# A change to a kernel

A Trainium2 kernel in Tile. Each change is traced through the code before it is run; then its result is given, and at the end why.

## The inputs

From the reference program:

~~~python
D_MODEL = 1024
BATCH = 1
SEQ = 2048
DEPTH = 1
DEC_BATCH = 8
DEC_SEQ = 8
PAST_LEN = 2048
PAGE_SIZE = 128
ATTN_WIDTH = D_MODEL // 2
POOL_WIDTH = D_MODEL - ATTN_WIDTH
HEAD_DIM = 64
N_HEADS = ATTN_WIDTH // HEAD_DIM
N_KV_HEADS = 2
GROUP = N_HEADS // N_KV_HEADS
WINDOW = 128
BLOCK = 128
ROPE_THETA = 10000.0
POOL_WINDOWS = (2, 4, 8, 16)
N_POOL_GROUPS = len(POOL_WINDOWS)
POOL_CG = POOL_WIDTH // N_POOL_GROUPS
POOL_BUF = max(POOL_WINDOWS) - 1
D_FF = 4 * D_MODEL
PLE_DIM = 256
EPS = 1e-6
Q_COLS = N_HEADS * HEAD_DIM
KV_COLS = N_KV_HEADS * HEAD_DIM
IN_COLS = Q_COLS + 2 * KV_COLS + POOL_WIDTH
NEG = -1e30
kernel_name = "hymba_pool_swa_sink_decoder_step"
_drawn_inputs = setup_inputs
def setup_inputs(seed: int = 0) -> dict:
    key = jax.random.key(seed)
    ks = jax.random.split(key, 24)
    f32 = jnp.float32
    nrm = lambda k, s: jax.random.normal(k, s, f32)
    gain = lambda k, n: 1.0 + 0.1 * nrm(k, (DEPTH, n))
    return {
        "x_prompt": nrm(ks[0], (BATCH, SEQ, D_MODEL)),
        "x_sample": nrm(ks[1], (DEC_BATCH, DEC_SEQ, D_MODEL)),
        "state_k": nrm(ks[2], (DEPTH, DEC_BATCH, WINDOW, N_KV_HEADS, HEAD_DIM)),
        "state_v": nrm(ks[3], (DEPTH, DEC_BATCH, WINDOW, N_KV_HEADS, HEAD_DIM)),
        "state_pool": nrm(ks[4], (DEPTH, DEC_BATCH, POOL_BUF, POOL_WIDTH)),
        "p_prompt": nrm(ks[5], (DEPTH, BATCH, SEQ, PLE_DIM)),
        "p_sample": nrm(ks[6], (DEPTH, DEC_BATCH, DEC_SEQ, PLE_DIM)),
        "w_in": nrm(ks[7], (DEPTH, D_MODEL, IN_COLS)) * D_MODEL ** -0.5,
        "attn_sinks": 0.5 * nrm(ks[8], (DEPTH, N_HEADS)),
        "pool_w": nrm(ks[9], (DEPTH, N_POOL_GROUPS, POOL_CG, POOL_CG)) * POOL_CG ** -0.5,
        "pool_scale": gain(ks[10], POOL_WIDTH),
        "g_attn_out": gain(ks[11], ATTN_WIDTH),
        "g_pool_out": gain(ks[12], POOL_WIDTH),
        "w_out": nrm(ks[13], (DEPTH, ATTN_WIDTH + POOL_WIDTH, D_MODEL)) * (ATTN_WIDTH + POOL_WIDTH) ** -0.5,
        "g_pre_mix": gain(ks[14], D_MODEL),
        "g_post_mix": gain(ks[15], D_MODEL),
        "g_pre_mlp": gain(ks[16], D_MODEL),
        "g_post_mlp": gain(ks[17], D_MODEL),
        "w_up": nrm(ks[18], (DEPTH, D_MODEL, D_FF)) * D_MODEL ** -0.5,
        "w_down": nrm(ks[19], (DEPTH, D_FF, D_MODEL)) * D_FF ** -0.5,
        "w_ple": nrm(ks[20], (DEPTH, PLE_DIM, D_MODEL)) * PLE_DIM ** -0.5,
        "w_ple_gate": nrm(ks[21], (DEPTH, D_MODEL, D_MODEL)) * D_MODEL ** -0.5,
        "b_ple_gate": 0.01 * nrm(ks[22], (DEPTH, D_MODEL)),
    }
def setup_inputs(seed=0):
    import zlib
    import numpy as np
    out = dict(_drawn_inputs(seed))
    spreads = {}
    factors = {'attn_sinks': 8.0, 'b_ple_gate': 57.55}
    for name, (base, spread) in spreads.items():
        noise = np.random.default_rng([zlib.crc32(name.encode()), seed]).standard_normal(out[name].shape)
        drawn = base * np.exp(spread * noise) if base else spread * noise
        out[name] = __import__('jax').numpy.asarray(drawn.astype(out[name].dtype))
    for name, factor in factors.items():
        out[name] = (out[name] * factor).astype(out[name].dtype)
    return out
~~~

## The kernel

This version passes the check below. Parts that the changes do not touch are left out, as marked.

~~~python
# ... lines 1 to 4 stand in the diff
from concourse import mybir
from concourse._compat import with_exitstack
F32 = mybir.dt.float32
F32R = mybir.dt.float32r
BF16 = mybir.dt.bfloat16
AF = mybir.ActivationFunctionType
ALU = mybir.AluOpType
PSUM = bass.MemoryType.PSUM
P = 128
D = 1024
SEQ = 2048
NDEC = 8
TDEC = 8
NS = NDEC * TDEC
PAST = 2048
WIN = 128
HD = 64
NH = 8
DFF = 4096
INC = 1280
PLE = 256
EPS = 1e-6
NEG = -1e30
NT = SEQ // P
POOL_W = (2, 4, 8, 16)
HALO = 15
# ... lines 31 to 39 stand in the diff
def constant_table():
    c = np.zeros((P, C_COLS), np.float32)
    p = np.arange(P)[:, None]
    j = np.arange(256)[None, :]
    c[:, C_MASK : C_MASK + 256] = np.where((j > p) & (j <= p + P), 0.0, NEG)
    b4, t = p // 32, p % 8
    for q in range(2):
        o = C_SMASK + q * 192
        js = np.arange(P)[None, :]
        c[:, o : o + P] = np.where(js > t, 0.0, NEG)
        jn = np.arange(NS)[None, :]
        ok = (jn // TDEC == q * 4 + b4) & (jn % TDEC <= t)
        c[:, o + P : o + 192] = np.where(ok, 0.0, NEG)
# ... lines 53 to 65 stand in the diff
    return np.concatenate([cos, cos, -sin, sin], axis=1)
@with_exitstack
def trunk(ctx: ExitStack, tc: tile.TileContext, i: dict, o: dict):
    nc = tc.nc
    V, A, G, T, SY = nc.vector, nc.scalar, nc.gpsimd, nc.tensor, nc.sync
# ... lines 71 to 74 left out
    w_in, w_out, w_up, w_down = (i[n][0] for n in ("w_in", "w_out", "w_up", "w_down"))
    w_ple, w_gate = i["w_ple"][0], i["w_ple_gate"][0]
    yp = o["y_prompt"][0]
    ys = o["y_sample"].rearrange("b t d -> (b t) d")
    def xrows(t):
        return xs if t < 0 else xp[t * P : (t + 1) * P]
# ... lines 81 to 96 stand in the diff
        w = sum(tn(t) for t in ts)
        mixd.append(dp.tile([P, 8, w], F32, name=f"mixd{b}"))
        order = [t for t in ts if t >= 0] + [t for t in ts if t < 0]
        off = 0
        for t in order:
            where[t] = (b, off)
            off += tn(t)
    def lo_of(out, full, hi):
        V.tensor_tensor(out=out, in0=full, in1=hi.bitcast(F32), op=ALU.subtract)
    def mm3(ps, lhs, rhs, first, last):
        T.matmul(ps, lhs[0], rhs[0], start=first, stop=False)
        T.matmul(ps, lhs[0], rhs[1], start=False, stop=False)
        T.matmul(ps, lhs[1], rhs[0], start=False, stop=last)
    def rstd_of(pool, ss, n, dim, cols=1):
        r = pool.tile([P, cols], F32, tag="rst", bufs=6, name="rst")
        G.tensor_scalar(out=r[:n], in0=ss, scalar1=1.0 / dim, scalar2=EPS, op0=ALU.mult, op1=ALU.add)
        q = pool.tile([P, cols], F32, tag="rsq", bufs=6, name="rsq")
# ... lines 114 to 151 stand in the diff
            V.tensor_tensor(out=pr, in0=pr, in1=raw[:, 512:1024].rearrange("p (g d) -> p g d", g=4), op=ALU.mult)
            A.copy(out=pw[:, 0], in_=pr)
            lo_of(pw[:, 1], pr, pw[:, 0])
        vps = []
        for r in range(3):
            vp = ca.tile([P, 2, 2, 192], F32R, name=f"vp{r}")
            G.memset(vp.bitcast(F32), 0.0)
            vps.append(vp)
# ... lines 160 to 189 stand in the diff
                        (wi[k][:, 0, c0 : c0 + cw], wi[k][:, 1, c0 : c0 + cw]),
# ... lines 191 to 262 stand in the diff
                sm = over.pool.tile([P, 4], F32, tag="sm", bufs=2, name="sm")
                for h2 in range(2):
                    sc = scp.tile([P, 2, 256], F32, tag="sc", name="sc")
                    for e in range(2):
# ... lines 267 to 290 left out
                es = over.pool.tile([P, 4], F32, tag="es", bufs=2, name="es")
                V.tensor_tensor(out=es, in0=nm, in1=sinkb[:, g * 4 : g * 4 + 4], op=ALU.add)
                A.activation(out=es, in_=es, func=AF.Exp)
                V.tensor_tensor(out=es, in0=es, in1=sm, op=ALU.add)
# ... lines 295 to 300 stand in the diff
                        T.transpose(ps[:, hh % 2, hh // 2, :], pr[:, hh, kb * P : (kb + 1) * P], ident)
                    pt = over.pool.tile([P, 2, 2, 2 * P], F32R, tag="pt", bufs=3, name="pt")
# ... lines 303 to 308 stand in the diff
                        vs = slice(64 - 64 * e, 192 - 64 * e)
                        mm3(
                            ov,
                            (vp[:, g, 0, vs], vp[:, g, 1, vs]),
                            (pt[:, 0, e], pt[:, 1, e]),
# ... lines 314 to 319 stand in the diff
            n = tn(t)
            nb, w = (NDEC, TDEC) if t < 0 else (1, P)
# ... lines 322 to 330 stand in the diff
                V.tensor_copy(ux[:, :, :, :HALO], ps[:, :, :ns].rearrange("p g (b j) -> p g b j", b=nb))
            elif t == 0:
                V.memset(ux[:, :, :, :HALO], 0.0)
            else:
                V.tensor_copy(ux[:, :, :, :HALO], state["ux"][:, :, :, P : P + HALO])
            ps = tr.tile([P, 4, P], F32, tag="tr", name="tru")
            for g in range(4):
                T.transpose(ps[:, g, :n], u[:n, g * P : (g + 1) * P], ident[:n, :n])
# ... lines 339 to 374 stand in the diff
            A.copy(out=mix[:, 4:8, :n], in_=pq[:, :, :n])
            A.activation(out=sq[:, 4:8, :n], in_=pq[:, :, :n], func=AF.Square)
        def finish(t, mix, sq):
            n = tn(t)
# ... lines 379 to 384 stand in the diff
            ss = pa.tile([P, 2], F32, tag="ss2", bufs=2, name="ss2")
            V.tensor_scalar(out=ss[:n], in0=ps[:n], scalar1=1.0 / 512, scalar2=EPS, op0=ALU.mult, op1=ALU.add)
# ... lines 387 to 406 stand in the diff
            V.tensor_copy(q2[:n], qr[:n].rearrange("p (g h) d -> p h g d", g=2))
            for hh in range(4):
                T.transpose(ps[:, hh * n : (hh + 1) * n], q2[:n, hh].rearrange("p g d -> p (g d)"), ident[:n, :n])
            T.transpose(ps[:, 4 * n : 5 * n], kr[:n].rearrange("p g d -> p (g d)"), ident[:n, :n])
            for hh in range(4):
# ... lines 412 to 417 stand in the diff
                gr = slice(g * 64, g * 64 + 64)
                sc = scp.tile([P, 2, 192], F32, tag="sc", name="scs")
                for q in range(2):
                    for b4 in range(4):
# ... lines 422 to 429 left out
                    T.matmul(
                        sc[:, q, P:],
                        qT[gr, q * 4 : q * 4 + 4].rearrange("p b h t -> p (b h t)"),
                        kn[gr, :],
# ... lines 434 to 439 stand in the diff
                for q in range(2):
                    V.tensor_tensor_reduce(
                        out=pr[:, q],
                        in0=sc[:, q],
                        in1=ct[:, C_SMASK + q * 192 : C_SMASK + (q + 1) * 192],
# ... lines 445 to 450 left out
                    A.activation(out=pr[:, q], in_=pr[:, q], func=AF.Exp, scale=-1.0, bias=nm[:, q : q + 1], accum_out=sm[:, q : q + 1])
                es = sp.tile([P, 2], F32, tag="ess", bufs=2, name="ess")
                A.activation(out=es, in_=nm, func=AF.Exp, bias=ssink[:, g : g + 1])
                V.tensor_tensor(out=es, in0=es, in1=sm, op=ALU.add)
# ... lines 455 to 466 stand in the diff
                for e in range(2):
                    er = slice(e * 64, e * 64 + 64)
                    pv = ptn[:n, g].rearrange("p q (b h e t) -> p e h (q b) t", b=4, h=2, e=2)[:, e]
                    T.matmul(po[er, 2 * g : 2 * g + 2].rearrange("p c b t -> p c (b t)"), vr[:n, gc], pv, start=True, stop=False)
                    for b in range(NDEC):
                        pb = pts[:, g, b // 4].rearrange("p (b h e t) -> p e b h t", b=4, h=2, e=2)[:, e, b % 4]
                        T.matmul(po[er, 2 * g : 2 * g + 2, b, :], sv[:, b, gc], pb, start=False, stop=b == NDEC - 1)
            pf = po.rearrange("p c b t -> p c (b t)")
            A.copy(out=mix[:, 0:4, :n], in_=pf)
# ... lines 476 to 516 stand in the diff
            else:
                for k, g in enumerate(gains):
                    A.mul(out=w[:, 0, k], in_=raw[:, k], mul=g)
                    V.scalar_tensor_tensor(
                        out=w[:, 1, k], in0=raw[:, k], scalar=g, in1=w[:, 0, k].bitcast(F32), op0=ALU.mult, op1=ALU.subtract
# ... lines 522 to 528 stand in the diff
            A.activation(out=junk[:n], in_=src, func=AF.Square, accum_out=ss[:n])
            return rstd_of(pb, ss[:n], n, D)
        def transposed(src, n, dst):
            for j in range(2):
                ps = trb.tile([P, 4, P], F32, tag="tr", name="trx")
                for c in range(4):
                    T.transpose(ps[:, c, :n], src[:n, (4 * j + c) * P : (4 * j + c + 1) * P], ident[:n, :n])
                d, off = dst[j]
                A.copy(out=d[:, 0, :, off : off + n], in_=ps[:, :, :n])
                lo_of(d[:, 1, :, off : off + n], ps[:, :, :n], d[:, 0, :, off : off + n])
        for b, ts in enumerate(BLOCKS):
            order = [t for t in ts if t >= 0] + [t for t in ts if t < 0]
            halves = [order[:3], order[3:]]
            wid = [sum(tn(t) for t in h) for h in halves]
            at = {}
            for h, tl in enumerate(halves):
                off = 0
                for t in tl:
# ... lines 547 to 573 stand in the diff
                    if nh == 0:
                        zs[t] = pb.tile([P, D], F32, tag="z", bufs=6, name="z")
                    pab = [acc.tile([P, 512], F32, tag="acc", name="pab") for _ in range(2)]
                    for cg in range(2):
# ... lines 578 to 591 left out
                    if nh == 1:
# ... lines 593 to 595 left out
                        rs = sumsq(z[:n], n)
                        V.scalar_tensor_tensor(out=z[:n], in0=z[:n], scalar=rs[:n], in1=bc["g_post_mix"][:n], op0=ALU.mult, op1=ALU.mult)
                        V.tensor_tensor(out=xt[:n], in0=xt[:n], in1=z[:n], op=ALU.add)
                        G.dma_start(x1d[:n, order.index(t)], xt[:n])
                        rs = sumsq(xt[:n], n)
                        hx = z
                        V.scalar_tensor_tensor(out=hx[:n], in0=xt[:n], scalar=rs[:n], in1=bc["g_pre_mlp"][:n], op0=ALU.mult, op1=ALU.mult)
                        for cg in range(2):
                            if hf[h][cg] is None:
                                hf[h][cg] = act_tile(wid[h])
                        transposed(hx, n, [(hf[h][0], off), (hf[h][1], off)])
# ... lines 607 to 625 stand in the diff
                    h, off = at[t]
                    if g == 0:
                        zs[t] = pb.tile([P, D], F32, tag="z", bufs=6, name="z")
                    for nh in range(2):
                        ns = slice(nh * 512, nh * 512 + 512)
                        ps = acc.tile([P, 512], F32, tag="acc", name="dn")
# ... lines 632 to 645 left out
            for t in order:
                n = tn(t)
                h, off = at[t]
# ... lines 649 to 651 left out
                rs = sumsq(z[:n], n)
                V.scalar_tensor_tensor(out=z[:n], in0=z[:n], scalar=rs[:n], in1=bc["g_post_mlp"][:n], op0=ALU.mult, op1=ALU.mult)
# ... lines 654 to 660 left out
                pt = pb.tile([P, PLE], F32, tag="pt", bufs=2, name="pt")
                SY.dma_start(pt[:n], psm if t < 0 else pp[t * P : (t + 1) * P])
                ps = trb.tile([P, 2, P], F32, tag="tr", name="trp")
# ... lines 664 to 667 left out
            for nh in range(2):
                ns = slice(nh * 512, nh * 512 + 512)
                wg = [wunit([2, 512], w_gate[u * 256 : (u + 1) * 256, ns].rearrange("(k p) f -> p k f", p=P)) for u in range(4)]
                wp = wunit([2, 512], w_ple[:, ns].rearrange("(k p) f -> p k f", p=P))
                for t in order:
                    n = tn(t)
                    h, off = at[t]
                    pg = acc.tile([P, 512], F32, tag="acc", name="pg")
# ... lines 676 to 685 left out
                    pl = acc.tile([P, 512], F32, tag="acc", name="pl")
# ... lines 687 to 695 left out
                    V.tensor_tensor(out=y[:n], in0=pg[:n], in1=bc["b_ple_gate"][:n, ns], op=ALU.add)
# ... lines 697 to 716 left out
def kernel(**inputs):
# ... lines 718 to 723 left out
    arrays, ins, outs = {}, {}, {}
    for n, a in given.items():
        arrays[f"in_{n}_dram"] = a
# ... lines 727 to 733 stand in the diff
~~~

## The check

Each version is built for the chip and then run in the instruction-level simulator with its race detector on. The run must end, and the outputs must be finite and agree with the reference within bounds. A version can fail by a data race, a semaphore race, a deadlock, NaN or inf, wrong values, a read of memory that it has not written, or a refusal by the build. The simulator fills memory that was never written with NaN and refuses most reads of bytes that still belong to an earlier tile. Tile gives a tile its slot at its first write; tiles of one tag take their slots in the order in which the code first writes them, while other ready work may be reordered; a deadlock over slots is found when the kernel is built. The race detector takes semaphore waits and drains, with what follows from them, as order. Queue order serves between TensorE's matmuls and transposes, except in the row-tile case below; on another engine it does not order a compute instruction's write after an earlier compute instruction's read, whatever the distance. It also counts as data races, when nothing orders them, two engines on one PSUM bank and 32-partition quadrant, reads included; two matmuls from different row tiles of one tiling mode into one bank and quadrant; and two Pool instructions in which different Q7 cores both read or both write the same 16 partitions, the cores being counted from each operand's start partition. A wait on an engine's compute instruction covers its earlier compute instructions. Most reads of SBUF or PSUM bytes last written under another tensor's name are refused, padding included.

## Change 1, to the kernel above

~~~diff
--- before.py
+++ after.py
@@ -1,4 +1,5 @@
 from contextlib import ExitStack
+from itertools import zip_longest
 import numpy as np
 import concourse.bass as bass
 import concourse.tile as tile
@@ -31,9 +32,10 @@
 C_MASK = 0
 C_SMASK = 256
 C_ICNT = C_SMASK + 2 * 192
-C_ONE = C_ICNT + 64
-C_HOT = C_ONE + 2
+C_HOT = C_ICNT + 64
 C_COLS = C_HOT + 4
+ORDER = "f f a f p f f p a a f f f f l l f f f a f p a f f f f p f a"
+ORDER0 = "f a p f f a a a p a f p f a f a a f f f"
 BLOCKS = [[-1, 0, 1, 2, 3, 4], [5, 6, 7, 8, 9], [10, 11, 12, 13, 14, 15]]
 def tn(t):
     return NS if t < 0 else P
@@ -53,13 +55,11 @@
     for g, w in enumerate(POOL_W):
         cnt = np.minimum(np.arange(16) + 1, w).astype(np.float32)
         c[:, C_ICNT + g * 16 : C_ICNT + (g + 1) * 16] = np.float32(1.0) / cnt
-    c[:, C_ONE] = 1.0
-    c[:, C_ONE + 1] = -0.5
     c[np.arange(P), C_HOT + (np.arange(P) // TDEC) % 4] = 1.0
     return c
 def rope_table():
     half = HD // 2
-    inv = (np.float32(10000.0) ** (-np.arange(half, dtype=np.float32) / np.float32(half))).astype(np.float32)
+    inv = (10000.0 ** (-np.arange(half) / half)).astype(np.float32)
     pos = np.concatenate([np.arange(SEQ), np.tile(PAST + np.arange(TDEC), NDEC)]).astype(np.float32)
     ang = (pos[:, None] * inv[None, :]).astype(np.float32)
     cos, sin = np.cos(ang).astype(np.float32), np.sin(ang).astype(np.float32)
@@ -81,16 +81,18 @@
     cp = ctx.enter_context(tc.tile_pool(name="cp", bufs=1))
     dp = ctx.enter_context(tc.tile_pool(name="dp", bufs=1, space=bass.MemoryType.DRAM))
     ct = cp.tile([P, C_COLS], F32, name="ct")
-    SY.dma_start(ct, i["consts"])
     ident = cp.tile([P, P], F32, name="ident")
     G.memset(ident, 0.0)
     G.affine_select(out=ident, in_=ident, compare_op=ALU.not_equal, fill=1.0, base=0, pattern=[[-1, P]], channel_multiplier=1)
     identr = cp.tile([P, P], F32R, name="identr")
     V.tensor_copy(identr, ident)
     rap = cp.tile([P, NT + 1, 2], F32, name="rap")
-    gout = cp.tile([P, 8], F32, name="gout")
-    ones = ct[:, C_ONE : C_ONE + 1]
-    mhalf = ct[:, C_ONE + 1 : C_ONE + 2]
+    gains = cp.tile([P, 16], F32, name="gains")
+    gpre, gout = gains[:, 0:8], gains[:, 8:16]
+    small = cp.tile([P, 8], F32, name="small")
+    ones, mhalf = small[:, 0:1], small[:, 1:2]
+    G.memset(ones, 1.0)
+    G.memset(mhalf, -0.5)
     mixd = []
     where = {}
     for b, ts in enumerate(BLOCKS):
@@ -114,38 +116,46 @@
         G.tensor_tensor(out=q[:n], in0=r[:n], in1=mhalf[:n].to_broadcast([n, cols]) if cols > 1 else mhalf[:n], op=ALU.pow)
         return q
     with ExitStack() as sa:
+        wp = sa.enter_context(tc.tile_pool(name="wp", bufs=1))
+        fp = sa.enter_context(tc.tile_pool(name="fp", bufs=2))
         ca = sa.enter_context(tc.tile_pool(name="ca", bufs=1))
         pa = sa.enter_context(tc.tile_pool(name="pa", bufs=2))
-        tr = sa.enter_context(tc.tile_pool(name="tr", bufs=2, space=PSUM))
         mmp = sa.enter_context(tc.tile_pool(name="mmp", bufs=2, space=PSUM))
         scp = sa.enter_context(tc.tile_pool(name="scp", bufs=2, space=PSUM))
+        tr = sa.enter_context(tc.tile_pool(name="tr", bufs=2, space=PSUM))
         op = sa.enter_context(tc.tile_pool(name="op", bufs=2, space=PSUM))
-        gpre = ca.tile([P, D], F32, name="gpre")
-        SY.dma_start(gpre, i["g_pre_mix"].to_broadcast([P, D]))
+        graw = pa.tile([16, P], F32, tag="u", bufs=2, name="graw", padded_shape=[16, 512])
+        SY.dma_start(graw[0:8], i["g_pre_mix"][0].rearrange("(k p) -> k p", p=P))
+        SY.dma_start(graw[8:12], i["g_attn_out"][0].rearrange("(k p) -> k p", p=P))
+        SY.dma_start(graw[12:16], i["g_pool_out"][0].rearrange("(k p) -> k p", p=P))
+        gps = tr.tile([P, 16], F32, tag="tr", name="gps", padded_shape=[P, 512])
+        T.transpose(gps, graw, ident[:16, :16])
+        V.tensor_copy(gains, gps)
         sinkb = ca.tile([P, NH], F32, name="sinkb")
-        SY.dma_start(sinkb, i["attn_sinks"].to_broadcast([P, NH]))
         nsink = ca.tile([P, NH], F32, name="nsink")
-        V.tensor_scalar_mul(nsink, sinkb, -1.0)
-        hot = ca.tile([P, 2, 4], F32, name="hot")
-        V.tensor_tensor(
-            out=hot,
-            in0=sinkb.rearrange("p (g h) -> p g h", g=2),
-            in1=ct[:, C_HOT : C_HOT + 4].unsqueeze(1).to_broadcast([P, 2, 4]),
-            op=ALU.mult,
-        )
-        ssink = ca.tile([P, 2], F32, name="ssink")
-        V.tensor_reduce(out=ssink, in_=hot, axis=mybir.AxisListType.X, op=ALU.add)
-        nssink = ca.tile([P, 2], F32, name="nssink")
-        V.tensor_scalar_mul(nssink, ssink, -1.0)
-        wi = [ca.tile([P, 2, INC], F32R, name=f"wi{k}") for k in range(8)]
+        ssink, nssink = small[:, 2:4], small[:, 4:6]
+        def load_sinks():
+            SY.dma_start(sinkb, i["attn_sinks"].to_broadcast([P, NH]))
+            V.tensor_scalar_mul(nsink, sinkb, -1.0)
+            hot = pa.tile([P, 2, 4], F32, tag="u", bufs=2, name="hot", padded_shape=[P, 2, 256])
+            V.tensor_tensor(
+                out=hot,
+                in0=sinkb.rearrange("p (g h) -> p g h", g=2),
+                in1=ct[:, C_HOT : C_HOT + 4].unsqueeze(1).to_broadcast([P, 2, 4]),
+                op=ALU.mult,
+            )
+            V.tensor_reduce(out=ssink, in_=hot, axis=mybir.AxisListType.X, op=ALU.add)
+            V.tensor_scalar_mul(nssink, ssink, -1.0)
+        wi = [wp.tile([P, 2, INC], F32R, name=f"wi{k}") for k in range(8)]
         pw = ca.tile([P, 2, 4, P], F32R, name="pw")
         def load_w_in(k):
-            raw = over.pool.tile([P, INC], F32, tag="raw", bufs=2, name="raw")
+            raw = over.pool.tile([P, INC], F32, tag="raw", bufs=4, name="raw")
             SY.dma_start(raw, w_in[k * P : (k + 1) * P, :])
-            A.copy(out=wi[k][:, 0], in_=raw)
-            lo_of(wi[k][:, 1], raw, wi[k][:, 0])
+            g = gpre[:, k : k + 1]
+            A.mul(out=wi[k][:, 0], in_=raw, mul=g)
+            V.scalar_tensor_tensor(out=wi[k][:, 1], in0=raw, scalar=g, in1=wi[k][:, 0].bitcast(F32), op0=ALU.mult, op1=ALU.subtract)
         def load_pool_w():
-            raw = over.pool.tile([P, INC], F32, tag="raw", bufs=2, name="raw")
+            raw = over.pool.tile([P, INC], F32, tag="raw", bufs=4, name="raw")
             pr = raw[:, 0:512].rearrange("p (g d) -> p g d", g=4)
             SY.dma_start(pr, i["pool_w"][0].rearrange("g c d -> c g d"))
             SY.dma_start(raw[:, 512:1024], i["pool_scale"].to_broadcast([P, 512]))
@@ -160,30 +170,35 @@
         state = {"kp": None, "ux": None}
         class over:
             pool = None
-        def front(t):
+        def head(t):
             n = tn(t)
-            x = pa.tile([P, D], F32, tag="x", bufs=2, name="x")
+            x = fp.tile([P, D], F32, tag="x", bufs=2, name="x")
             SY.dma_start(x[:n], xrows(t))
-            cs = pa.tile([P, 128], F32, tag="cs", bufs=2, name="cs")
+            cs = fp.tile([P, 128], F32, tag="cs", bufs=2, name="cs")
             r0 = SEQ if t < 0 else t * P
             SY.dma_start(cs[:n], i["rope"][r0 : r0 + n])
-            junk = pa.tile([P, D], BF16, tag="junk", bufs=1, name="junk")
+            junk = fp.tile([P, D], BF16, tag="rb", bufs=2, name="junk")
             ss = pa.tile([P, 1], F32, tag="ss", bufs=3, name="ss")
             A.activation(out=junk[:n], in_=x[:n], func=AF.Square, accum_out=ss[:n])
             rs = rstd_of(pa, ss[:n], n, D)
-            V.scalar_tensor_tensor(out=x[:n], in0=x[:n], scalar=rs[:n], in1=gpre[:n], op0=ALU.mult, op1=ALU.mult)
+            V.tensor_scalar_mul(cs[:n], cs[:n], rs[:n])
+            return x, cs, rs
+        def front(t, x, cs, rs, res):
+            n = tn(t)
             hTs = []
             for j in range(2):
-                hT = pa.tile([P, 2, 4, P], F32R, tag="hT", bufs=3, name="hT")
+                hT = fp.tile([P, 2, 4, P], F32R, tag="hT", bufs=4, name="hT")
                 hTs.append(hT)
                 ps = tr.tile([P, 4, P], F32, tag="tr", name="trh")
                 for c in range(4):
                     T.transpose(ps[:, c, :n], x[:n, (j * 4 + c) * P : (j * 4 + c + 1) * P], ident[:n, :n])
                 A.copy(out=hT[:, 0, :, :n], in_=ps[:, :, :n])
                 lo_of(hT[:, 1, :, :n], ps[:, :, :n], hT[:, 0, :, :n])
-            def gemm(c0, cw, name):
-                ps = mmp.tile([P, 512], F32, tag="mm", name=name)
+                yield
+            def gemm(c0, cw, ps, step=2):
                 for k in range(8):
+                    if k and k % step == 0:
+                        yield
                     mm3(
                         ps[:n, :cw],
                         (hTs[k // 4][:, 0, k % 4, :n], hTs[k // 4][:, 1, k % 4, :n]),
@@ -191,72 +206,93 @@
                         k == 0,
                         k == 7,
                     )
-                return ps
             def rope(ps, h, out):
                 s = ps.rearrange("p (h d) -> p h d", h=h)
-                b = pa.tile([P, 8, HD], F32, tag="rb", bufs=2, name="rb")[:n, :h]
+                b = fp.tile([P, 8, HD], F32, tag="rb", bufs=2, name="rb")[:n, :h]
                 cc = cs[:n, 0:64].unsqueeze(1).to_broadcast([n, h, 64])
                 V.tensor_tensor(out=out, in0=s, in1=cc, op=ALU.mult)
                 for u in range(2):
                     sn = cs[:n, 64 + u * 32 : 96 + u * 32].unsqueeze(1).to_broadcast([n, h, 32])
                     V.tensor_tensor(out=b[:, :, u * 32 : u * 32 + 32], in0=s[:, :, (1 - u) * 32 : (1 - u) * 32 + 32], in1=sn, op=ALU.mult)
                 G.tensor_tensor(out=out, in0=out, in1=b, op=ALU.add)
-            kvps = gemm(512, 256, "kvps")
-            kr = pa.tile([P, 2, HD], F32, tag="kr", bufs=2, name="kr")
+            kvps = mmp.tile([P, 512], F32, tag="mm", name="kvps")
+            if t < 0:
+                qps = mmp.tile([P, 512], F32, tag="mm", name="qps")
+                ups = op.tile([P, 512], F32, tag="o", name="ups")
+                for _ in zip_longest(gemm(512, 256, kvps, 1), gemm(0, 512, qps, 1), gemm(768, 512, ups, 1)):
+                    pass
+            else:
+                yield from gemm(512, 256, kvps)
+            kr = fp.tile([P, 2, HD], F32, tag="kr", bufs=2, name="kr")
             rope(kvps[:n, 0:128], 2, kr[:n])
             vr = None
             if t < 0 or t == NT - 1:
-                vr = pa.tile([P, 128], F32, tag="vr", bufs=1, name="vr")
-                A.copy(out=vr[:n], in_=kvps[:n, 128:256])
+                vr = fp.tile([P, 128], F32, tag="vr", bufs=1, name="vr")
+                A.mul(out=vr[:n], in_=kvps[:n, 128:256], mul=rs[:n])
             if t >= 0:
                 vp = vps[t % 3]
                 vv = kvps[:, 128:256].rearrange("p (g d) -> p g d", g=2)
-                A.copy(out=vp[:, :, 0, 64:128], in_=vv)
-                lo_of(vp[:, :, 1, 64:128], vv, vp[:, :, 0, 64:128])
-            qps = gemm(0, 512, "qps")
-            qr = pa.tile([P, NH, HD], F32, tag="qr", bufs=2, name="qr")
+                A.mul(out=vp[:, :, 0, 64:128], in_=vv, mul=rs)
+                V.scalar_tensor_tensor(
+                    out=vp[:, :, 1, 64:128], in0=vv, scalar=rs, in1=vp[:, :, 0, 64:128].bitcast(F32), op0=ALU.mult, op1=ALU.subtract
+                )
+            yield
+            if t >= 0:
+                qps = mmp.tile([P, 512], F32, tag="mm", name="qps")
+                yield from gemm(0, 512, qps)
+            qr = fp.tile([P, NH, HD], F32, tag="qr", bufs=2, name="qr")
             rope(qps[:n, :512], NH, qr[:n])
-            ups = gemm(768, 512, "ups")
+            kp = qT = None
+            if t >= 0:
+                khl = over.pool.tile([P, 2, 4, HD], F32R, tag="khl", bufs=1, name="khl")
+                kb = kr.unsqueeze(2).to_broadcast([P, 2, 2, HD])
+                V.tensor_copy(khl[:, :, 0:2, :], kb)
+                lo_of(khl[:, :, 2:4, :], kb, khl[:, :, 0:2, :])
+                qhl = over.pool.tile([P, NH, 2, HD], F32R, tag="qhl", bufs=1, name="qhl")
+                V.tensor_copy(qhl[:, :, 0, :], qr)
+                lo_of(qhl[:, :, 1, :], qr, qhl[:, :, 0, :])
+            yield
+            if t >= 0:
+                ups = mmp.tile([P, 512], F32, tag="mm", name="ups")
+            for j, _ in enumerate(gemm(768, 512, ups) if t >= 0 else ()):
+                yield
+                if j == 0:
+                    kp = over.pool.tile([P, 4, 256], F32R, tag="kp", bufs=2, name="kp")
+                    ps = tr.tile([P, 4, P], F32R, tag="tr", name="trk")
+                    for g in range(2):
+                        for e in range(2):
+                            T.transpose(ps[:, g * 2 + e, :], khl[:, g, 2 * e : 2 * e + 2, :].rearrange("p a d -> p (a d)"), identr)
+                    A.copy(out=kp[:, :, P:], in_=ps.bitcast(F32))
+                    if t > 0:
+                        V.tensor_copy(kp[:, :, :P], state["kp"][:, :, P:].bitcast(F32))
+                    state["kp"] = kp
+                    yield
+                if j == 2:
+                    qT = over.pool.tile([P, NH, P], F32R, tag="qT", bufs=1, name="qT")
+                    for j in range(2):
+                        ps = tr.tile([P, 4, P], F32R, tag="tr", name="trq")
+                        for c in range(4):
+                            T.transpose(ps[:, c, :], qhl[:, 4 * j + c].rearrange("p a d -> p (a d)"), identr)
+                        A.copy(out=qT[:, 4 * j : 4 * j + 4, :], in_=ps.bitcast(F32))
+                    yield
             u = pa.tile([P, 512], F32, tag="u", bufs=2, name="u")
-            A.copy(out=u[:n], in_=ups[:n])
+            A.mul(out=u[:n], in_=ups[:n], mul=rs[:n])
             if t == NT - 1:
-                G.dma_start(o["new_k_prompt"][0, 0], kr)
-                G.dma_start(o["new_v_prompt"][0, 0], vr.rearrange("p (g d) -> p g d", g=2))
-                G.dma_start(o["new_pool_prompt"][0, 0], u[P - HALO : P])
+                SY.dma_start(o["new_k_prompt"][0, 0], kr)
+                SY.dma_start(o["new_v_prompt"][0, 0], vr.rearrange("p (g d) -> p g d", g=2))
+                SY.dma_start(o["new_pool_prompt"][0, 0], u[P - HALO : P])
             if t < 0:
                 for b in range(NDEC):
                     rows = slice(b * TDEC, (b + 1) * TDEC)
-                    G.dma_start(o["new_k_sample"][0, b, WIN - TDEC :], kr[rows])
-                    G.dma_start(o["new_v_sample"][0, b, WIN - TDEC :], vr[rows].rearrange("p (g d) -> p g d", g=2))
-                    G.dma_start(o["new_pool_sample"][0, b, HALO - TDEC :], u[rows])
-            return kr, vr, qr, u
-        def attention(t, kr, qr, mix, sq):
+                    SY.dma_start(o["new_k_sample"][0, b, WIN - TDEC :], kr[rows])
+                    SY.dma_start(o["new_v_sample"][0, b, WIN - TDEC :], vr[rows].rearrange("p (g d) -> p g d", g=2))
+                    SY.dma_start(o["new_pool_sample"][0, b, HALO - TDEC :], u[rows])
+            res.extend([kr, vr, qr, u, kp, qT])
+        def attention(t, kp, qT, mix, sq):
             nk = 1 if t == 0 else 2
-            khl = over.pool.tile([P, 2, 4, HD], F32R, tag="khl", bufs=1, name="khl")
-            kb = kr.unsqueeze(2).to_broadcast([P, 2, 2, HD])
-            V.tensor_copy(khl[:, :, 0:2, :], kb)
-            lo_of(khl[:, :, 2:4, :], kb, khl[:, :, 0:2, :])
-            kp = over.pool.tile([P, 4, 256], F32R, tag="kp", bufs=2, name="kp")
-            ps = tr.tile([P, 4, P], F32R, tag="tr", name="trk")
-            for g in range(2):
-                for e in range(2):
-                    T.transpose(ps[:, g * 2 + e, :], khl[:, g, 2 * e : 2 * e + 2, :].rearrange("p a d -> p (a d)"), identr)
-            A.copy(out=kp[:, :, P:], in_=ps.bitcast(F32))
-            if t > 0:
-                V.tensor_copy(kp[:, :, :P], state["kp"][:, :, P:].bitcast(F32))
-            state["kp"] = kp
-            qhl = over.pool.tile([P, NH, 2, HD], F32R, tag="qhl", bufs=1, name="qhl")
-            V.tensor_copy(qhl[:, :, 0, :], qr)
-            lo_of(qhl[:, :, 1, :], qr, qhl[:, :, 0, :])
-            qT = over.pool.tile([P, NH, P], F32R, tag="qT", bufs=1, name="qT")
-            for j in range(2):
-                ps = tr.tile([P, 4, P], F32R, tag="tr", name="trq")
-                for c in range(4):
-                    T.transpose(ps[:, c, :], qhl[:, 4 * j + c].rearrange("p a d -> p (a d)"), identr)
-                A.copy(out=qT[:, 4 * j : 4 * j + 4, :], in_=ps.bitcast(F32))
             k0 = 256 - nk * P
             nkey = nk * P
-            po = op.tile([P, 4, P], F32, tag="o", name="po")
+            prs = []
             for g in range(2):
                 pr = over.pool.tile([P, 4, 256], F32, tag="pr", bufs=2, name="pr")
                 nm = over.pool.tile([P, 4], F32, tag="nm", bufs=2, name="nm")
@@ -295,6 +331,12 @@
                 V.reciprocal(es, es)
                 for hh in range(4):
                     V.tensor_scalar_mul(pr[:, hh, :nkey], pr[:, hh, :nkey], es[:, hh : hh + 1])
+                prs.append(pr)
+                yield
+            po = op.tile([P, 4, P], F32, tag="o", name="po")
+            for g in range(2):
+                pr = prs[g]
+                pts = []
                 for kb in range(nk):
                     ps = tr.tile([P, 2, 2, P], F32, tag="tr", name="trp")
                     for hh in range(4):
@@ -303,6 +345,10 @@
                     pv = ps.rearrange("p a b q -> p a (b q)")
                     A.copy(out=pt[:, 0], in_=pv)
                     lo_of(pt[:, 1], pv, pt[:, 0])
+                    pts.append(pt)
+                yield
+                for kb in range(nk):
+                    pt = pts[kb]
                     vp = vps[(t - nk + 1 + kb) % 3]
                     ov = po[:, 2 * g : 2 * g + 2, :].rearrange("p c q -> p (c q)")
                     for e in range(2):
@@ -314,6 +360,8 @@
                             kb == 0 and e == 0,
                             kb == nk - 1 and e == 1,
                         )
+                if g == 0:
+                    yield
             A.copy(out=mix[:, 0:4, :], in_=po)
             A.activation(out=sq[:, 0:4, :], in_=po, func=AF.Square)
         def pooling(t, u, mix, sq):
@@ -322,9 +370,8 @@
             L = HALO + w
             ux = pa.tile([P, 4, nb, L], F32, tag="ux", bufs=2, name="ux", padded_shape=[P, 4, nb, 184 // nb])
             if t < 0:
-                sp = over.pool.tile([P, 512], F32, tag="sp", bufs=1, name="sp")
+                sp = past[2]
                 ns = NDEC * HALO
-                SY.dma_start(sp[:ns], i["state_pool"][0].rearrange("b j c -> (b j) c"))
                 ps = tr.tile([P, 4, P], F32, tag="tr", name="trs")
                 for g in range(4):
                     T.transpose(ps[:, g, :ns], sp[:ns, g * P : (g + 1) * P], ident[:ns, :ns])
@@ -339,36 +386,38 @@
             A.copy(out=ux[:, :, :, HALO:], in_=ps[:, :, :n].rearrange("p g (b w) -> p g b w", b=nb))
             if t >= 0:
                 state["ux"] = ux
-            s = None
+            us = pa.tile([P, 2, 4, nb, L], F32, tag="us", bufs=1, name="us", padded_shape=[P, 2, 4, nb, 184 // nb])
+            def m(ap, gs, a, b):
+                v = ap[:, gs, :, a:b]
+                return v.rearrange("p g b l -> p (g b) l") if nb > 1 else v[:, :, 0, :]
+            for lev in range(4):
+                d = 1 << lev
+                src = ux if lev == 0 else us[:, (lev - 1) % 2]
+                gs = slice(lev, 4)
+                lo = 2 * d - 1
+                G.tensor_tensor(
+                    out=m(us[:, lev % 2], gs, lo, L), in0=m(src, gs, lo, L), in1=m(src, gs, lo - d, L - d), op=ALU.add
+                )
+            yield
             r = pa.tile([P, 4, P], F32, tag="r", bufs=1, name="r")
             for lev in range(4):
-                d = 1 << lev
-                src = ux if lev == 0 else s
-                gs = slice(lev, 4)
-                lo = 2 * d - 1
-                s2 = pa.tile([P, 4, nb, L], F32, tag="us", bufs=2, name="us", padded_shape=[P, 4, nb, 184 // nb])
-                def m(ap, a, b):
-                    v = ap[:, gs, :, a:b]
-                    return v.rearrange("p g b l -> p (g b) l") if nb > 1 else v[:, :, 0, :]
-                G.tensor_tensor(out=m(s2, lo, L), in0=m(src, lo, L), in1=m(src, lo - d, L - d), op=ALU.add)
-                s = s2
-                rv = r[:, lev, :n].rearrange("p (b w) -> p b w", b=nb)
+                s = us[:, lev % 2, lev]
                 V.scalar_tensor_tensor(
-                    out=rv,
-                    in0=s[:, lev, :, HALO:],
-                    scalar=1.0 / (2 * d),
+                    out=r[:, lev, :n].rearrange("p (b w) -> p b w", b=nb),
+                    in0=s[:, :, HALO:],
+                    scalar=1.0 / (2 << lev),
                     in1=ux[:, lev, :, HALO:],
                     op0=ALU.mult,
                     op1=ALU.subtract,
                 )
                 if t == 0:
-                    e = s[:, lev, 0, HALO : HALO + 16]
                     ic = ct[:, C_ICNT + lev * 16 : C_ICNT + (lev + 1) * 16]
-                    V.tensor_tensor(out=r[:, lev, :16], in0=e, in1=ic, op=ALU.mult)
+                    V.tensor_tensor(out=r[:, lev, :16], in0=s[:, 0, HALO : HALO + 16], in1=ic, op=ALU.mult)
                     V.tensor_tensor(out=r[:, lev, :16], in0=r[:, lev, :16], in1=ux[:, lev, 0, HALO : HALO + 16], op=ALU.subtract)
             rr = pa.tile([P, 2, 4, P], F32R, tag="rr", bufs=1, name="rr")
             V.tensor_copy(rr[:, 0, :, :n], r[:, :, :n])
             lo_of(rr[:, 1, :, :n], r[:, :, :n], rr[:, 0, :, :n])
+            yield
             pq = op.tile([P, 4, P], F32, tag="o", name="pq")
             for g in range(4):
                 mm3(pq[:, g, :n], (pw[:, 0, g], pw[:, 1, g]), (rr[:, 0, g, :n], rr[:, 1, g, :n]), True, True)
@@ -379,6 +428,7 @@
             s4 = sq.rearrange("p (h c) q -> p h c q", h=2)
             G.tensor_tensor(out=s4[:, :, 0:2, :n], in0=s4[:, :, 0:2, :n], in1=s4[:, :, 2:4, :n], op=ALU.add)
             G.tensor_tensor(out=s4[:, :, 0, :n], in0=s4[:, :, 0, :n], in1=s4[:, :, 1, :n], op=ALU.add)
+            yield
             ps = op.tile([P, 2], F32, tag="o", name="pss")
             for h in range(2):
                 T.matmul(ps[:n, h : h + 1], s4[:, h, 0, :n], ones, start=True, stop=True)
@@ -387,20 +437,31 @@
             for h in range(2):
                 G.tensor_tensor(out=rap[:n, t + 1, h : h + 1], in0=ss[:n, h : h + 1], in1=mhalf[:n], op=ALU.pow)
             b, off = where[t]
-            G.dma_start(mixd[b][:, :, off : off + n], mix[:, :, :n])
+            SY.dma_start(mixd[b][:, :, off : off + n], mix[:, :, :n])
+        def load_past():
+            sp = over.pool
+            sks = []
+            for j in range(2):
+                sk = sp.tile([P, 4, P], F32, tag="sk", bufs=2, name="sk")
+                SY.dma_start(sk, i["state_k"][0, 4 * j : 4 * j + 4].rearrange("b s g d -> s b (g d)"))
+                sks.append(sk)
+            su = sp.tile([P, 512], F32, name="su")
+            SY.dma_start(su[: NDEC * HALO], i["state_pool"][0].rearrange("b j c -> (b j) c"))
+            sv = sp.tile([P, NDEC, P], F32, tag="raw", bufs=4, name="sv", padded_shape=[P, NDEC, 160])
+            SY.dma_start(sv, i["state_v"][0].rearrange("b s g d -> s b (g d)"))
+            return sv, sks, su
         def sample_attention(kr, vr, qr, mix, sq):
             n = NS
             sp = over.pool
-            sv = sp.tile([P, NDEC, P], F32, name="sv")
-            SY.dma_start(sv, i["state_v"][0].rearrange("b s g d -> s b (g d)"))
-            kT = sp.tile([P, NDEC, P], F32, name="kT")
+            sv, sks, _ = past
+            kT = sp.tile([P, NDEC, P], F32, tag="raw", bufs=4, name="kT", padded_shape=[P, NDEC, 160])
             for j in range(2):
-                sk = sp.tile([P, 4, P], F32, tag="sk", bufs=2, name="sk")
-                SY.dma_start(sk, i["state_k"][0, 4 * j : 4 * j + 4].rearrange("b s g d -> s b (g d)"))
+                sk = sks[j]
                 ps = tr.tile([P, 4, P], F32, tag="tr", name="trk")
                 for c in range(4):
                     T.transpose(ps[:, c, :], sk[:, c, :], ident)
                 V.tensor_copy(kT[:, 4 * j : 4 * j + 4, :], ps)
+                yield
             qT = sp.tile([P, NDEC, 4, TDEC], F32, name="qTs")
             ps = tr.tile([P, 512], F32, tag="tr", name="trq")
             q2 = sp.tile([P, 4, 2, HD], F32, name="q2")
@@ -412,6 +473,7 @@
                 V.tensor_copy(qT[:, :, hh, :], ps[:, hh * n : (hh + 1) * n].rearrange("p (b t) -> p b t", b=NDEC))
             kn = sp.tile([P, n], F32, name="kn")
             V.tensor_copy(kn, ps[:, 4 * n : 5 * n])
+            yield
             pts = sp.tile([P, 2, 2, P], F32, name="pts")
             ptn = sp.tile([P, 2, 2, P], F32, name="ptn")
             for g in range(2):
@@ -434,6 +496,7 @@
                         start=True,
                         stop=True,
                     )
+                yield
                 pr = sp.tile([P, 2, 192], F32, tag="prs", bufs=2, name="prs")
                 nm = sp.tile([P, 2], F32, tag="nms", bufs=2, name="nms")
                 sm = sp.tile([P, 2], F32, tag="sms", bufs=2, name="sms")
@@ -455,12 +518,14 @@
                 V.reciprocal(es, es)
                 for q in range(2):
                     V.tensor_scalar_mul(pr[:, q], pr[:, q], es[:, q : q + 1])
+                yield
                 pt = tr.tile([P, 2, 2, P], F32, tag="tr", name="trps")
                 for q in range(2):
                     T.transpose(pt[:, 0, q], pr[:, q, :P], ident)
                     T.transpose(pt[:n, 1, q], pr[:, q, P:], ident)
                 V.tensor_copy(pts[:, g], pt[:, 0])
                 V.tensor_copy(ptn[:n, g], pt[:n, 1])
+            yield
             po = op.tile([P, 4, NDEC, TDEC], F32, tag="o", name="pos")
             for g in range(2):
                 gc = slice(g * 64, g * 64 + 64)
@@ -476,41 +541,67 @@
             A.activation(out=sq[:, 0:4, :n], in_=pf, func=AF.Square)
         over_s = tc.tile_pool(name="over_s", bufs=1, reuse_waits="tile")
         over.pool = over_s.__enter__()
+        def run(*gens):
+            for g in gens:
+                for _ in g:
+                    pass
+        def weave(order, **gens):
+            for c in order.split():
+                next(gens[c], None)
+            run(*(g for c, g in gens.items() if c != "p"))
+        heads = {-1: head(-1)}
         for k in range(8):
             load_w_in(k)
+        heads[0] = head(0)
+        past = load_past()
+        SY.dma_start(ct, i["consts"])
+        load_sinks()
+        res = {t: [] for t in range(-1, NT)}
+        run(front(-1, *heads[-1], res[-1]))
         load_pool_w()
-        for c in range(2):
-            SY.dma_start(gout[:, 4 * c : 4 * c + 4], i["g_attn_out" if c == 0 else "g_pool_out"][0].rearrange("(c p) -> p c", p=P))
-        G.dma_start(o["new_k_sample"][0, :, : WIN - TDEC], i["state_k"][0, :, TDEC:])
-        G.dma_start(o["new_v_sample"][0, :, : WIN - TDEC], i["state_v"][0, :, TDEC:])
-        G.dma_start(o["new_pool_sample"][0, :, : HALO - TDEC], i["state_pool"][0, :, TDEC:])
-        for t in [-1] + list(range(NT)):
-            kr, vr, qr, u = front(t)
+        def tail(t, u, mix, sq):
+            yield from pooling(t, u, mix, sq)
+            yield
+            yield from finish(t, mix, sq)
+        last = iter(())
+        for t in range(-1, NT):
+            kr, vr, qr, u, kp, qT = res[t]
             mix = pa.tile([P, 8, P], F32, tag="mix", bufs=2, name="mix")
-            sq = pa.tile([P, 8, P], F32, tag="sq", bufs=1, name="sq")
+            sq = pa.tile([P, 8, P], F32, tag="sq", bufs=2, name="sq")
+            if t + 2 < NT:
+                heads[t + 2] = head(t + 2)
+            f = front(t + 1, *heads[t + 1], res[t + 1]) if t + 1 < NT else iter(())
+            p = tail(t, u, mix, sq)
             if t < 0:
-                sample_attention(kr, vr, qr, mix, sq)
-            else:
-                attention(t, kr, qr, mix, sq)
-            pooling(t, u, mix, sq)
-            finish(t, mix, sq)
-            if t < 0:
+                a = sample_attention(kr, vr, qr, mix, sq)
+                for c in ORDER0.split():
+                    next({"a": a, "p": p, "f": f}[c], None)
+                run(a, p)
                 over_s.__exit__(None, None, None)
                 over.pool = sa.enter_context(tc.tile_pool(name="over_p", bufs=1, reuse_waits="tile"))
+                run(f)
+            else:
+                weave(ORDER, a=attention(t, kp, qT, mix, sq), p=p, f=f, l=last)
+                last = p
+        run(last)
+        SY.dma_start(o["new_k_sample"][0, :, : WIN - TDEC], i["state_k"][0, :, TDEC:])
+        SY.dma_start(o["new_v_sample"][0, :, : WIN - TDEC], i["state_v"][0, :, TDEC:])
+        SY.dma_start(o["new_pool_sample"][0, :, : HALO - TDEC], i["state_pool"][0, :, TDEC:])
     with ExitStack() as sb:
-        cb = sb.enter_context(tc.tile_pool(name="cb", bufs=1))
-        pb = sb.enter_context(tc.tile_pool(name="pb", bufs=2))
-        trb = sb.enter_context(tc.tile_pool(name="trb", bufs=2, space=PSUM))
-        upp = sb.enter_context(tc.tile_pool(name="upp", bufs=2, space=PSUM))
-        acc = sb.enter_context(tc.tile_pool(name="acc", bufs=4, space=PSUM))
+        def pool(name, bufs=1, **k):
+            return sb.enter_context(tc.tile_pool(name=name, bufs=bufs, reuse_waits="tile", **k))
+        rawp, actp, wup, pb, cb = pool("rawp"), pool("actp"), pool("wup"), pool("pb"), pool("cb")
+        acc = pool("acc", 4, space=PSUM)
+        trb = pool("trb", 2, space=PSUM)
+        upp = pool("upp", 2, space=PSUM)
         bc = {}
-        for name in ("g_post_mix", "g_pre_mlp", "g_post_mlp", "b_ple_gate"):
+        def rows_of(name):
             bc[name] = cb.tile([P, D], F32, name=name)
             SY.dma_start(bc[name], i[name].to_broadcast([P, D]))
         def wunit(shape, load, gains=None):
-            raw = pb.tile([P, *shape], F32, tag="raw", bufs=3, name="raw")
+            raw = rawp.tile([P, *shape], F32, tag="raw", bufs=3, name="raw")
             SY.dma_start(raw, load)
-            w = pb.tile([P, 2, *shape], F32R, tag="w", bufs=6, name="w")
+            w = wup.tile([P, 2, *shape], F32R, tag="w", bufs=6, name="w")
             if gains is None:
                 A.copy(out=w[:, 0], in_=raw)
                 lo_of(w[:, 1], raw, w[:, 0])
@@ -522,7 +613,7 @@
                     )
             return w
         def act_tile(hw):
-            return pb.tile([P, 2, 4, hw], F32R, tag="act", bufs=6, name="act", padded_shape=[P, 2, 4, 384])
+            return actp.tile([P, 2, 4, hw], F32R, tag="act", bufs=6, name="act", padded_shape=[P, 2, 4, 384])
         def sumsq(src, n):
             junk = pb.tile([P, D], BF16, tag="junk", bufs=1, name="junk")
             ss = pb.tile([P, 1], F32, tag="ss", bufs=3, name="ss")
@@ -547,27 +638,35 @@
                     at[t] = (h, off)
                     off += tn(t)
             mx = [[None, None], [None, None]]
-            for h in range(2):
-                for cg in range(2):
-                    mx[h][cg] = act_tile(wid[h])
-                    for c in range(0, 4, 2):
-                        raw = pb.tile([P, 2, wid[h]], F32, tag="raw", bufs=3, name="rawm", padded_shape=[P, 2, 512])
-                        o0 = 0 if h == 0 else wid[0]
-                        SY.dma_start(raw, mixd[b][:, cg * 4 + c : cg * 4 + c + 2, o0 : o0 + wid[h]])
-                        A.copy(out=mx[h][cg][:, 0, c : c + 2], in_=raw)
-                        lo_of(mx[h][cg][:, 1, c : c + 2], raw, mx[h][cg][:, 0, c : c + 2])
+            def load_mix(h, cg):
+                mx[h][cg] = act_tile(wid[h])
+                for c in range(0, 4, 2):
+                    raw = rawp.tile([P, 2, wid[h]], F32, tag="raw", bufs=3, name="rawm", padded_shape=[P, 2, 512])
+                    o0 = 0 if h == 0 else wid[0]
+                    SY.dma_start(raw, mixd[b][:, cg * 4 + c : cg * 4 + c + 2, o0 : o0 + wid[h]])
+                    A.copy(out=mx[h][cg][:, 0, c : c + 2], in_=raw)
+                    lo_of(mx[h][cg][:, 1, c : c + 2], raw, mx[h][cg][:, 0, c : c + 2])
             zs, hf = {}, [[None, None], [None, None]]
             x1d = dp.tile([P, len(order), D], F32, name=f"x1d{b}")
             for nh in range(2):
                 ns = slice(nh * 512, nh * 512 + 512)
-                wu = [
-                    wunit(
-                        [2, 512],
-                        w_out[u * 256 : (u + 1) * 256, ns].rearrange("(k p) f -> p k f", p=P),
-                        [gout[:, 2 * u + k : 2 * u + k + 1] for k in range(2)],
+                wu = []
+                for u in range(4):
+                    if nh == 0 and u % 2 == 0:
+                        load_mix(0, u // 2)
+                    wu.append(
+                        wunit(
+                            [2, 512],
+                            w_out[u * 256 : (u + 1) * 256, ns].rearrange("(k p) f -> p k f", p=P),
+                            [gout[:, 2 * u + k : 2 * u + k + 1] for k in range(2)],
+                        )
                     )
-                    for u in range(4)
-                ]
+                if nh == 0:
+                    load_mix(1, 0)
+                    load_mix(1, 1)
+                    if b == 0:
+                        for name in ("g_post_mix", "g_pre_mlp", "g_post_mlp", "b_ple_gate"):
+                            rows_of(name)
                 for t in order:
                     n = tn(t)
                     h, off = at[t]
@@ -607,19 +706,29 @@
             zs = {}
             for g in range(DFF // 512):
                 ff = [act_tile(wid[h]) for h in range(2)]
-                for c in range(4):
+                def up(c, w, h):
+                    ps = upp.tile([P, 512], F32, tag="up", name="up")
+                    for k in range(8):
+                        a = hf[h][k // 4]
+                        mm3(ps[:, : wid[h]], (w[:, 0, k], w[:, 1, k]), (a[:, 0, k % 4], a[:, 1, k % 4]), k == 0, k == 7)
+                    r = pb.tile([P, 384], F32, tag="relu", bufs=2, name="relu")[:, : wid[h]]
+                    A.activation(out=r, in_=ps[:, : wid[h]], func=AF.Relu)
+                    A.activation(out=r, in_=r, func=AF.Square)
+                    V.tensor_copy(ff[h][:, 0, c], r)
+                    lo_of(ff[h][:, 1, c], r, ff[h][:, 0, c])
+                def up_w(c):
                     f0 = (g * 4 + c) * P
-                    w = wunit([8, P], w_up[:, f0 : f0 + P].rearrange("(k p) f -> p k f", p=P))
+                    return wunit([8, P], w_up[:, f0 : f0 + P].rearrange("(k p) f -> p k f", p=P))
+                if g == 0:
+                    ws = [up_w(c) for c in range(4)]
                     for h in range(2):
-                        ps = upp.tile([P, 512], F32, tag="up", name="up")
-                        for k in range(8):
-                            a = hf[h][k // 4]
-                            mm3(ps[:, : wid[h]], (w[:, 0, k], w[:, 1, k]), (a[:, 0, k % 4], a[:, 1, k % 4]), k == 0, k == 7)
-                        r = pb.tile([P, 384], F32, tag="relu", bufs=2, name="relu")[:, : wid[h]]
-                        A.activation(out=r, in_=ps[:, : wid[h]], func=AF.Relu)
-                        A.activation(out=r, in_=r, func=AF.Square)
-                        V.tensor_copy(ff[h][:, 0, c], r)
-                        lo_of(ff[h][:, 1, c], r, ff[h][:, 0, c])
+                        for c in range(4):
+                            up(c, ws[c], h)
+                else:
+                    for c in range(4):
+                        w = up_w(c)
+                        for h in range(2):
+                            up(c, w, h)
                 wd = [wunit([D], w_down[(g * 4 + c) * P : (g * 4 + c + 1) * P, :]) for c in range(4)]
                 for t in order:
                     n = tn(t)
@@ -727,7 +836,7 @@
         ins[n] = nc.dram_tensor(f"in_{n}_dram", a.shape, mybir.dt.from_np(a.dtype), kind="ExternalInput").ap()
     for n, s in _OUTS:
         outs[n] = nc.dram_tensor(f"out_{n}_dram", s, F32, kind="ExternalOutput").ap()
-    with tile.TileContext(nc) as tc:
+    with tile.TileContext(nc, schedule_with_timeline_sim=True) as tc:
         trunk(tc, ins, outs)
     r = run_bass_kernel_spmd(nc, [arrays], core_ids=[0])
     return tuple(r.results[0][f"out_{n}_dram"] for n, _ in _OUTS)
~~~

### Trace

1. Hunks in order.
- Header: `zip_longest`, `ORDER`, `ORDER0`, and `C_HOT` moved down by 2.
- Tables: the one and -0.5 columns go; `inv` is computed in float64.
- Setup: `gains`, `small`; the `ct` load comes later.
- Pools: `wp` and `fp` are new; `graw` and `hot` share tag "u"; "raw" has 4 slots; `w_in` is scaled by `gpre`.
- Head/front: the front is split, `rs` is applied after the gemms, and it becomes a generator; `khl`, `kp`, `qhl`, `qT` are built there.
- Attention, pooling, finish and sample attention become generators; `us` is one tile of two halves; "sq" gets 2 slots.
- `load_past`, driver loop with `weave`, and the state copies moved to the end.
- Phase B: separate pools, `load_mix`, four up weights held at g == 0, and the timeline scheduler flag.

2. Constants. `C_COLS` is 256+384+64+4 = 708. `ones` and `mhalf` are memset into `small[:, 0:1]` and `[:, 1:2]`, `ssink` is columns 2:4, `nssink` is 4:6. They are disjoint, and each is written before use. `ct` is loaded before `load_sinks` reads `C_HOT`. The float64 `inv` moves an angle by about one rounding: near 1e-4 at position 2055.

3. Gains. `graw` rows 0:8, 8:12, 12:16 are all filled by DMA; the transpose gives [128, 16], so `gpre` takes columns 0:8 and `gout` 8:16, attention gains first. That matches the former `gout`.

4. Is the norm still complete? The gemm sees x times g·w. `cs` is multiplied by `rs` and serves both cos and sin; v and u get `mul=rs`. Every consumer has exactly one factor `rs`.

5. SBUF space, in bytes per partition, with 32-byte padding.
- `cp`: 2848+512+512+160+64+32 = 4128.
- `wp`: 81920.
- `fp`: 8192+1024+4096+16384+1024+512+4096 = 35328.
- `ca`: 64+4096+9216 = 13376.
- `pa`: 96+384+4096+5888+5888+2048+4096+8192+8192+64 = 38944.
- `over_p`: 192+2048+8192+4096+4096+8192+12288 = 39104.
- The sum is 212800 against about 208 KiB. It only just fits, as far as the printed tiles show. `over_s` is smaller, at 37312. PSUM is 2+2+2+2 banks.

6. Does `front(0)` take `khl` from `over_s` before that pool closes? Its yields are 2 (transposes), 3 (kv gemm), 1, 3 (q gemm), so `khl` is built at next 10. `ORDER0` has f nine times. The tenth comes in `run(f)`, after `over.pool` is replaced. It closes exactly.

7. Slots across the weave.
- `front(t+1)` writes `qT` (one slot) at next 15. Before the second a at token 9, f has run 5 times, so both score steps of attention(t) have been emitted by then.
- `kp` has 2 slots; `kp(t+1)` takes that of `kp(t-1)`, whose readers are all emitted.
- `vps[(t+1) % 3]` was last read by attention(t-1), which the previous `weave` completed.
- `x` and `cs` for t+2 take the slots of t, and front(t) is finished.
- `pt` has 3 slots; the fourth is written after the g = 0 matmuls are emitted.

8. `us`: level 0 writes half 0 groups 0:4 from 1, level 1 half 1 groups 1:4 from 3, level 2 half 0 groups 2:4 from 7, level 3 half 1 group 3 from 15. Reads at `lo - d` start at 0, 1, 3, 7, all written. Group `lev` of half `lev % 2` survives to the later reads.

9. Is `sq` fully written before `finish` sums it? Attention writes `sq[:, 0:4, :]` only at its end: `A.activation(out=sq[:, 0:4, :], in_=po, func=AF.Square)`. Its yields are: after g = 0 scores, after g = 1 scores, after g = 0 `pts`, `if g == 0: yield`, after g = 1 `pts`. That is five, so the write is emitted by the sixth next.

10. The tail's yields: p1 ends after the `us` levels; p2 after `rr`; p3 runs `pq` and `sq[:, 4:8]`, leaves pooling and stops at the bare `yield` in `tail`; p4 enters `finish` and runs `G.tensor_tensor(out=s4[:, :, 0:2, :n], in0=s4[:, :, 0:2, :n], in1=s4[:, :, 2:4, :n], op=ALU.add)` and the second add, then yields. All lines between are printed, with no further yield.

11. `ORDER` by token number: a at 3, 9, 10, 20, 23, 30; p at 5, 8, 22, 28. So p4 is token 28 and a6 is token 30. The GpSimd adds over `s4`, whose h = 0 half is `sq[:, 0:4]`, are emitted before ScalarE's write of that half. Tile takes its dependences from the code's order, so the late write becomes a write after that read, and nothing holds the read back for attention's result.

12. Which bytes does the read meet? At t = -1, `ORDER0` has p three times (p3 = the bare yield) and then `run(a, p)` finishes `a` first, so `sq(-1)` is sound, in slot 0. At t = 0 `ORDER` is used first. `sq(0)` takes slot 1 at its first write, `sq[:, 4:8]` in p3. Chunks 0:4 of slot 1 have never been written; `pa` was opened early and no other tile owned that place. The first add reads 2 KiB per partition of unwritten NaN bytes. At t = 1 the slot would hold the older `sq(-1)` data.

13. Had the read been allowed, a6 would overwrite chunks 0:4 with plain squares and the matmul over `s4[:, 0, 0]` would sum only chunk 0 of four, giving a wrong attention norm in every prompt tile. That is a second consequence of the same order, met later.

14. Remaining places. `l` finishes the previous tail: l1 runs `pss` and the store of `mix`, l2 finds it exhausted. `mixd` is written for all tiles before phase B. At g == 0 four `w` of six slots are held, which is enough. `load_mix` fills all four `mx` tiles before the matmuls; `rows_of` runs before `bc` is read. The "raw" slots in `over_s` rotate as w_in ×8, `sv`, pool_w, `kT`, with earlier readers already emitted.

15. Weighing. The early read of `sq` at t = 0 follows from yield counts alone, so it holds on every schedule. It is met before any output is compared, and the simulator should stop on bytes never written. Wrong norms would be the outcome only if that read slipped through. The forecast is a read of unwritten memory in `finish(0)`.

Verdict before the run: it reads memory that it has not written, or goes out of bounds (chance of passing: 4 in 100).

### Result

The version read memory that it had not written, or went out of bounds.

~~~text
RuntimeError: Attempt to read data for sbuf tensor sq_669 (id: 100) accessed memory that's partially uninitialized
~~~

## Trying a fix

Steps 11 and 12 found this. The message's `sq_669` is a tile named `sq`, left partly unwritten because p4 is token 28 of `ORDER` and a6 is token 30. Exchanging those two tokens supplies the missing order and keeps every yield and generator that the change brought in.

~~~diff
--- before.py
+++ after.py
@@ -35,5 +35,5 @@
 C_HOT = C_ICNT + 64
 C_COLS = C_HOT + 4
-ORDER = "f f a f p f f p a a f f f f l l f f f a f p a f f f f p f a"
+ORDER = "f f a f p f f p a a f f f f l l f f f a f p a f f f f a f p"
 ORDER0 = "f a p f f a a a p a f p f a f a a f f f"
 BLOCKS = [[-1, 0, 1, 2, 3, 4], [5, 6, 7, 8, 9], [10, 11, 12, 13, 14, 15]]
~~~

Now a6 writes `sq[:, 0:4]` at token 28 and p4 adds at token 30, after `sq[:, 4:8]` from p3. The front is exhausted by its sixteenth next at token 26, so its slots see no new order. `pss` still comes in the next tile's l1, after both readers of `po`. Tile sizes stay the same. The remaining risk is a second fault hidden by the first, in phase B or in the tight SBUF total; it weighs little. Chance of passing: 88 in 100.

The patched version passed the check.

The run confirms that the version passes once a6 stands at token 28 and p4 at token 30; the patched version was not run on a chip. The patch cures the fault. It gives up no printed overlap with the front, since the `f` at token 29 finds an exhausted generator. Placing the `yield` of `finish` before its two adds would be another place to mend, as l1 would then run them after attention has ended; that was not run.

## Why change 1 failed

Tile derives its dependences from the order in which the code emits instructions, so `finish` has to be emitted after both writers of `sq`. Before the change, `attention`, `pooling` and `finish` were plain calls in that order, which protected the adds. On a chip the failing version would add old bytes, and plain squares would then overwrite the sum, giving a wrong attention norm (not run).

The trace in hindsight. The trace's forecast was right, by the right cause; steps 9 to 12 decided it. The wrong norm of step 13 was not run; the patched version does not have it, because the adds are there emitted after attention ends. The pass settles that the build accepts the patched version, with a recount of 212800 bytes against about 208 KiB over the printed tiles, and that nothing that the check catches lay hidden behind the stop once this order is mended.

To carry over. When a kernel's emission is split into generators woven by an order string, count the yields of each and check, in every iteration, that each read of a shared tile is emitted after the writes whose values it needs. In the first iteration to use a slot such a fault can read unwritten memory; in a later one it can read the slot's old values.
